# A change to a kernel

A Trainium2 kernel in raw Bass. Each change is traced through the code before it is run; then its result is given, and at the end why.

## The inputs

From the reference program:

~~~python
D_MODEL = 1024
BATCH = 1
SEQ = 512
DEPTH = 2
GRID_W = 64
CTX_LEN = 256
N_MIXERS = 2
GLA_HEADS = 4
GLA_DK = D_MODEL // 2
GLA_DV = D_MODEL
GLA_DK_HEAD = GLA_DK // GLA_HEADS
GLA_DV_HEAD = GLA_DV // GLA_HEADS
GLA_LOW_RANK = 16
GLA_GATE_NORM = 16.0
GLA_CHUNK = 64
ROPE_BASE = 10000.0
NA_HEADS = 16
NA_HEAD_DIM = D_MODEL // NA_HEADS
NA_KH = 8
NA_KW = 16
D_FF = 2816
CONV_W = 3
EPS = 1e-6
MLA_HEADS = 8
QK_NOPE_DIM = 64
QK_ROPE_DIM = 32
QK_HEAD_DIM = QK_NOPE_DIM + QK_ROPE_DIM
V_HEAD_DIM = 64
Q_LORA_RANK = 384
KV_LORA_RANK = 256
ROPE_THETA = 10000.0
Q_BLOCK = 128
RWKV_HEAD_DIM = 64
RWKV_HEADS = 4
RWKV_WIDTH = RWKV_HEADS * RWKV_HEAD_DIM
DECAY_LORA = 64
AAA_LORA = 64
GATE_LORA = 128
MV_LORA = 32
GN_EPS = 64e-5
CONV_WIDTH = 256
CONV_K = 3
D_FF_2 = 4 * D_MODEL
N_BRANCH = 3
NORM_EPS = 1e-6
GATE_COLS = N_BRANCH * D_MODEL
MLA_COLS = Q_LORA_RANK + KV_LORA_RANK + QK_ROPE_DIM
RWKV_COLS = 3 * RWKV_WIDTH + DECAY_LORA + AAA_LORA + GATE_LORA
def setup_inputs(seed=0):
    out = dict(first_inputs(seed))
    for name, value in second_inputs(seed + 1).items():
        if name != "x":
            out[name + "_2"] = value
    return out
def setup_inputs(seed=0):
    import zlib
    import numpy as np
    out = dict(_drawn_inputs(seed))
    spreads = {}
    factors = {'norm1_g': 4.235,
     'norm2_g': 4.04,
     'ffn_conv_b': 6.329,
     'gla_a_b': 3.822,
     'gla_norm_g': 7.955,
     'na_rpb': 8.0,
     'mla_q_a_norm_2': 8.0,
     'mla_kv_a_norm_2': 6.423,
     'mla_q_norm_2': 8.0,
     'mla_k_norm_2': 8.0,
     'rwkv_w2_2': 5.763,
     'rwkv_a0_2': 4.202,
     'rwkv_k_k_2': 2.858,
     'rwkv_k_a_2': 2.706,
     'rwkv_ln_w_2': 3.156,
     'rwkv_ln_b_2': 8.0,
     'rwkv_v_mu_2': 3.514,
     'rwkv_v0_2': 7.405}
    for name, (base, spread) in spreads.items():
        noise = np.random.default_rng([zlib.crc32(name.encode()), seed]).standard_normal(out[name].shape)
        drawn = base * np.exp(spread * noise) if base else spread * noise
        out[name] = __import__('jax').numpy.asarray(drawn.astype(out[name].dtype))
    for name, factor in factors.items():
        out[name] = (out[name] * factor).astype(out[name].dtype)
    return out
~~~

## The kernel

This version passes the check below. Parts that the changes do not touch are left out, as marked.

~~~python
import itertools
import numpy as np
import concourse.bass as bass
import concourse.mybir as mybir
F32 = mybir.dt.float32
I32 = mybir.dt.int32
FR = mybir.dt.float32r
ALU = mybir.AluOpType
ACT = mybir.ActivationFunctionType
AX = mybir.AxisListType
D = 1024
TL, TC = 512, 256
TA = TL + TC
NEG = -1e30
HG = 4
CH = 128
# ... lines 17 to 28 left out
    at, out = 0, {}
# ... lines 30 to 37 left out
    at, out = 0, {}
# ... lines 39 to 42 left out
def bc(ap, axis, n):
    dims = [list(x) for x in ap.ap]
    dims.insert(axis, [0, n])
    return bass.AP(ap.tensor, ap.offset, dims)
# ... lines 47 to 52 left out
    def at(self, *key):
        if not key or key[0] is None:
            return None, 0
        if not self.sem:
            return None, 0
        return self.sem[key[0]], self.count[key]
# ... lines 59 to 64 left out
    def then_inc(self, sem, by):
        return self
class Port:
# ... lines 68 to 82 left out
    def wait_ge(self, sem, n):
        if sem is None or n <= self.seen.get(sem.name, 0):
            return
        self.seen[sem.name] = n
        if self.eng is not None:
            self.eng.wait_ge(sem, n)
# ... lines 89 to 97 left out
    def mm(self, o, l, r, start, stop):
        return self.eng.matmul(o, lhsT=l, rhs=r, start=start, stop=stop) if self.eng else Nothing()
# ... lines 100 to 103 left out
    def f(self, o, i, func, bias=0.0, scale=1.0, total=None):
        self.behind()
        return self.eng.activation(o, i, func, bias=bias, scale=scale, accum_out=total) if self.eng else Nothing()
    def tt(self, o, a, b, op):
        self.behind()
        return self.eng.tensor_tensor(o, a, b, op) if self.eng else Nothing()
    def ts(self, o, a, s1, s2, op0, op1):
        self.behind()
        if self.eng is None:
            return Nothing()
        return self.eng.tensor_scalar(o, a, s1, s2, op0, op1) if s2 is not None else self.eng.tensor_scalar(o, a, s1, None, op0)
    def stt(self, o, a, s, b, op0, op1):
        self.behind()
        return self.eng.scalar_tensor_tensor(out=o, in0=a, scalar=s, in1=b, op0=op0, op1=op1) if self.eng else Nothing()
# ... lines 118 to 123 left out
    def recip(self, o, i):
        self.behind()
        return self.eng.reciprocal(o, i) if self.eng else Nothing()
# ... lines 127 to 150 left out
        self.ev, self.PS, self.ids, self.size, self.freed, self.i = ev, PS, ids, size, freed, 0
# ... lines 152 to 155 left out
        before = []
# ... lines 157 to 161 left out
def program(nc, T, out, ctx):
    ev = Events()
    at = ev.at
# ... lines 165 to 171 left out
    Xt = ctx.enter_context(nc.sbuf_tensor("Xt", [128, 8 * TA], F32))
    SV = ctx.enter_context(nc.sbuf_tensor("SV", [128, NV], F32))
    MODt = ctx.enter_context(nc.sbuf_tensor("MODt", [128, 2 * 96], F32))
    AT = ctx.enter_context(nc.sbuf_tensor("AT", [128, 4 * 16], F32))
    KC = ctx.enter_context(nc.sbuf_tensor("KC", [128, 128 * 3], F32))
# ... lines 177 to 179 left out
    NBt = ctx.enter_context(nc.sbuf_tensor("NBt", [128, 2 * TA + 2 * TL], F32))
# ... lines 181 to 187 left out
    scr = ctx.enter_context(nc.sbuf_tensor("scr", [128, SCR], F32))
    def one_pass(name, o, n):
        return nc.alloc_sbuf_tensor_at(name, [128, n], FR, offset=at_ + 4 * o)
    FF = [one_pass("ffn_h", 0, 16 * TA), one_pass("ffn_g", 16 * TA, 16 * TA), one_pass("ffn_w", 32 * TA, 4 * 2048)]
    GF = [one_pass(n, 8 * TA + o, m) for n, o, m in (("mrg_m", 16 * TL, 8 * TL), ("mrg_n", 8 * TL, 8 * TL))]
    PF = [one_pass("mix_h", 16 * TA, 8 * TA), one_pass("mix_l", 8 * TA, 8 * TA)]
    NF = [one_pass("na_h", 0, 8 * TA), one_pass("na_l", 8 * TA + 4096, 8 * TA), one_pass("na_w", 8 * TA + 10240, 6144)]
# ... lines 195 to 197 left out
    X = Xt[:, :].rearrange("p (k t) -> p k t", k=8)
    H = Ht[:, :].rearrange("p (k t) -> p k t", k=8)
    ident, ones, bd64 = KC[:, 0:128], KC[:, 128:256], KC[:, 256:384]
    acc, rstd = NBt[:, 0:TA], NBt[:, TA:2 * TA]
    sqt = [NBt[:, 2 * TA + i * TL:2 * TA + i * TL + TL] for i in range(2)]
    MOD = [MODt[:, 96 * i:96 * i + 96].rearrange("p (n s) -> p n s", s=2) for i in range(2)]
# ... lines 204 to 207 left out
    LAT, CTX, LOW = (TC, TL), (0, TC), (0, TL)
    def like(x, o):
        return x if len(o.shape) == 2 else x.rearrange("p (a b) -> p a b", a=o.shape[1])
    def V(name, j=0, n=1):
        o, _ = VS[name]
        return SV[:, o + j:o + j + n]
# ... lines 214 to 224 left out
    def psum(*key):
        b, size = ev.bank.get(key, (0, 1))
        return PS[:, 512 * b:512 * (b + size)]
    def stream(sp, key, freed, parts):
        i = turn["slot"] % NSLOT
        turn["slot"] += 1
        before = turn["used"].get(i)
# ... lines 232 to 236 left out
        for W, k0, nk, c0, cw in parts:
            v = ring[:, o:o + nk * cw].rearrange("p (k c) -> p k c", k=nk)
            src = W[k0 * 128:(k0 + nk) * 128, c0:c0 + cw].rearrange("(k p) c -> p k c", p=128)
# ... lines 240 to 242 left out
    def loaded(*key):
        return at(f"w{ev.slot.get(key, 0)}_in", *key)
    def slot(key, *parts):
        o, got = ev.slot.get(key, 0) * SLOT, []
        for nk, cw in parts:
# ... lines 248 to 250 left out
    def raw(key, n):
        o = ev.slot.get(key, 0) * SLOT
        return ring[:, o:o + n]
# ... lines 254 to 256 left out
    class Split:
        def __init__(self, name, specs, at_, n, done, size=SLOT):
# ... lines 259 to 270 left out
        def act(self, act, upto):
            for j in range(self.made["act"], min(upto, len(self.specs))):
                W, k0, nk, c0, cw = self.specs[j]
                act.wait_ge(*loaded(self.name, j))
                if j >= self.n:
                    act.wait_ge(*at(*self.done(j - self.n)))
                act.f(self.view(j, 0), raw((self.name, j), nk * cw), ACT.Copy).then_inc(*act.up("w_hi", self.name, j))
                self.made["act"] = j + 1
        def dve(self, dve, upto):
            for j in range(self.made["dve"], min(upto, len(self.specs))):
                W, k0, nk, c0, cw = self.specs[j]
                dve.wait_ge(*at("w_hi", self.name, j))
# ... lines 283 to 289 stand in the diff
        for t in range(nt):
            for s in range(len(segs)):
                o[t, s], before = ring_.take(*freed(t, s))
# ... lines 293 to 311 stand in the diff
    def square_act(act, st, n, s, seg, z):
        t0, tn = seg
        if n == 0:
            act.f(acc[:, t0:t0 + tn], X[:, n, t0:t0 + tn], ACT.Square, scale=1 / 32).then_inc(*act.up("sq", st, n, s))
        else:
            act.f(sqt[z][:, 0:tn], X[:, n, t0:t0 + tn], ACT.Square, scale=1 / 32).then_inc(*act.up("sq", st, n, s))
    def square_add(e, name, st, n, s, seg, z):
        t0, tn = seg
        e.wait_ge(*at("sq", st, n, s))
        e.tt(acc[:, t0:t0 + tn], acc[:, t0:t0 + tn], sqt[z][:, 0:tn], ALU.add).then_inc(*e.up(name, st, n, s))
    def chunked(z, n):
        return z[:, 0:128 * n].rearrange("p (c t) -> p c t", c=n)
    def rs_at(seg):
        return rs8[:, seg[0] // 128:(seg[0] + seg[1]) // 128]
    def sums_pe(pe, o, src, n):
        for c in range(n):
            t = pe.mm(o[:, 2 * c:2 * c + 2], src[:, 128 * c:128 * c + 128], ones[:, 0:2], True, True)
        return t
    def sums_of(o, n):
        return o[:, 0:2 * n].rearrange("p (c w) -> p c w", w=2)[:, :, 0]
    def rstd_pe(pe, rg, st, segs, names):
        for s, (t0, tn) in enumerate(segs):
            o, before = rg.take("rs_v", st, s, 0)
            emptied(pe, before)
            pe.wait_ge(*at("ones"))
            pe.wait_ge(*at(names[s], st, 7, s))
            sums_pe(pe, o, acc[:, t0:t0 + tn], tn // 128).then_inc(*pe.up("rs_full", st, s))
    def rows_pe(pe, rg, st, segs):
        for s, (t0, tn) in enumerate(segs):
            o, before = rg.take("nx", st, 7, s)
            emptied(pe, before)
            pe.wait_ge(*at("rs_v", st, s, 2))
            pe.mm(o[:, 0:tn], ones, rstd[:, t0:t0 + tn], True, True).then_inc(*pe.up("rs_full", st, s, "row"))
    def rstd_dve(dve, st, segs):
        for s, seg in enumerate(segs):
# ... lines 347 to 350 left out
        for s, seg in enumerate(segs):
# ... lines 352 to 354 left out
    def rstd_act(act, st, segs):
        for s, seg in enumerate(segs):
            act.wait_ge(*at("rs_v", st, s, 1))
            act.f(rs_at(seg), rs_at(seg), ACT.Sqrt).then_inc(*act.up("rstd", st, s))
    def rstd_of(st, s, tn):
        return psum("nx", st, 7, s)[:, 0:tn]
    def norm_dve(dve, st, segs, gain, shift, lo):
        late, z = [], 0
        def low():
            k, s, y = late.pop(0)
            hi_, lo_ = lo(k, *segs[s])
            y = like(y, lo_)
            hi_ = hi_ if len(hi_.shape) == len(lo_.shape) else like(hi_, lo_)
# ... lines 368 to 372 left out
        for k in range(8):
            for s, (t0, tn) in enumerate(segs):
# ... lines 375 to 377 left out
                dve.stt(y, X[:, k, t0:t0 + tn], gain(k, s), rstd_of(st, s, tn), ALU.mult,
                        ALU.mult).then_inc(*dve.up("nx", st, k, s))
# ... lines 380 to 384 left out
    def norm_act(act, st, segs, shift, hi):
        z = 0
        for k in range(8):
            for s, (t0, tn) in enumerate(segs):
                act.wait_ge(*at("nx", st, k, s))
                o, y = hi(k, t0, tn)[0], sqt[z % 2][:, 0:tn]
                y = like(y, o)
                z += 1
                if shift is not None:
# ... lines 394 to 399 stand in the diff
    def ada_sp(sp, i, g0, g1):
        for g in range(g0, g1):
            for half in range(2):
                stream(sp, ("ada", i, g, half), ("ada_pe", "ada_full", i, g, half), [(T["ada_w"][i], 4 * half, 4, g * 512, 512)])
            for _ in range(6):
                yield
    def ada_pe(pe, rg, i, g0, g1):
        for g in range(g0, g1):
# ... lines 408 to 410 left out
            for half in range(2):
                v, = slot(("ada", i, g, half), (4, 512))
                pe.wait_ge(*loaded("ada", i, g, half))
# ... lines 414 to 457 left out
    O = ga(8 * TA).rearrange("p (k t) -> p k t", k=8)
# ... lines 459 to 463 left out
    QK = [ga(2 * TA).rearrange("p (w t) -> p w t", w=2) for _ in range(2)]
# ... lines 465 to 476 left out
    S = [[ga(256), ga(256)], [ga(256), ga(256)]]
# ... lines 478 to 482 left out
    LC = (LAT, CTX)
# ... lines 484 to 522 left out
    def gla_plan():
        steps, got = gla_steps(), []
        for n, lane_a, lane_b in G_SEGS:
# ... lines 526 to 531 left out
            for m, c in enumerate(front):
# ... lines 533 to 540 left out
                na = 0
# ... lines 542 to 586 left out
    def gla_sp(sp):
# ... lines 588 to 592 left out
        W = T["gla_w_in"][0]
# ... lines 594 to 624 left out
        for half in range(2):
            load_mod(0, half)
        run(gla_run(lambda k: idles(LEV + 2), lambda k: idles(6), lambda h: idles(3), lambda h: tile("qk", h, 22), lambda h: tile("v", h, 13),
                    lambda h: idles(22), lambda h: idles(3), lambda h: idles(14), lambda h: tile("finish", h, 23), mods))
    def gla_pe(pe):
        rg = banks(range(8))
# ... lines 631 to 635 left out
        for s, (t0, tn) in enumerate(LC):
# ... lines 637 to 692 left out
        def ready(h):
            for _ in range(3):
                yield
# ... lines 696 to 855 left out
        for part, _ in enumerate(gla_run(levels, chunks, inputs, qk, v, gates, ready, back, finish, mods)):
# ... lines 857 to 868 left out
        gain, shift = ada_gain(0, 0, [0, 1])
# ... lines 870 to 937 left out
        def ready(h):
            for _ in range(3):
                yield
# ... lines 941 to 1024 left out
        gain, shift = ada_gain(0, 0, [0, 1])
# ... lines 1026 to 1030 left out
        for s, (t0, tn) in enumerate(LC):
# ... lines 1032 to 1077 left out
        def ready(h):
            dve.wait_ge(*at("decay_exp", "kde", h, 1))
            dve.wait_ge(*at("gla_made", "g_in", h, 1, 1))
            dve.tt(kd(h, 1), QK[h % 2][:, 1, :], kd(h, 1), ALU.mult).then_inc(*dve.up("decay", "kd", h, 1))
            for _ in range(3):
                yield
# ... lines 1084 to 1216 left out
    def gla_pool(pool):
        for n in range(1, 8):
            square_add(pool, "ss_p", "g", n, 1, CTX, 1)
        def qk(h):
# ... lines 1221 to 1238 left out
        def ready(h):
# ... lines 1240 to 1252 left out
        def levels(k):
            h, seg = g_items[k]
            qk = QK[h % 2]
# ... lines 1256 to 1278 left out
    FW = 32 * TA + 4 * SLOT - 8 * TA
    fac = [scr[:, FW + z * TA:FW + z * TA + TA] for z in range(2)]
    f_col = [0, 1]
    def ffn_groups(i):
        got = [("out", 0, 2 * n, 8) for n in range(4)]
        for f0, nf in FCUTS:
# ... lines 1285 to 1291 left out
        for what, f0, n, nk in ffn_groups(i):
# ... lines 1293 to 1301 left out
    def ffn_segs(i):
        return (LAT, CTX) if i == 0 else (LAT,)
# ... lines 1304 to 1317 left out
    Hs = lambda k, t0, tn: ff_at(FF[0], k, t0, tn)
    Gs = lambda k, t0, tn: ff_at(FF[1], k, t0, tn)
    def freed_by(i, j, what, f0, n):
        st = f"f{i}"
        if what in ("out", "down"):
            return lambda t, s: ("x", st, what, f0, n + t, s)
        if what == "gate":
            return lambda t, s: ("cv", st, f0 + n + t, s)
        return lambda t, s: ("gv", st, f0 + n + t, s)
    def ffn_sp(sp, i):
# ... lines 1328 to 1347 stand in the diff
        split.act(act, 1)
        for k in range(8):
# ... lines 1350 to 1396 stand in the diff
                squares(j, what, f0, n, "na" if i == 0 else "fin")
        if i:
            m_in_act(act, 0, 1)
        act.end(st)
    def j_down(i, f0):
        return [j for j, g in enumerate(ffn_groups(i)) if g[0] == "down" and g[1] < f0][-1]
    def j_value(i):
        return [j for j, g in enumerate(ffn_groups(i)) if g[0] == "value"][-1]
    def ffn_dve(dve, i):
        st, segs, split = f"f{i}", ffn_segs(i), ffn_split(i)
        dve.after("gla" if i == 0 else "na")
        split.dve(dve, 1)
        for k in range(8):
            for s, (t0, tn) in enumerate(segs):
                hi, lo = mix_at(i, k, t0, tn)
                dve.wait_ge(*at("mix_hi", i, k, s))
# ... lines 1413 to 1455 stand in the diff
    naa = Arena()
    NO = naa(8 * TL).rearrange("p (k t) -> p k t", k=8)
# ... lines 1458 to 1460 left out
    VX = [naa(9 * 128).rearrange("p (c e) -> p c e", c=9) for _ in range(2)]
    Pm = [naa(1024).rearrange("p (h t) -> p h t", h=2) for _ in range(2)]
# ... lines 1463 to 1468 stand in the diff
    NKEY = (0, 64, 192, 256)
    V_AT = [TC + 128 * c for c in range(4)] + [TC + 64 + 128 * c for c in range(3)] + [0, 128]
# ... lines 1471 to 1476 stand in the diff
        for it, (tl, m) in enumerate(na_work):
            if m == 0:
                bg = project(tl + 1)
            spread(it)
# ... lines 1481 to 1494 left out
    def na_sp(sp):
        W = T["na_w_qkv"][0]
        todo = [(p, tl) for tl in range(8) for p in ("qk", "v")]
# ... lines 1498 to 1509 left out
        def scores(it):
            if it < 3:
                sp.after("f0")
            else:
                sp.wait_ge(*at("na_max", "n_mx", it - 3, 1))
            sp.dma(nbias[it % 3], T["na_bias"][it]).then_inc(*sp.up(f"ld_bias{it % 3}", it))
# ... lines 1516 to 1523 stand in the diff
        def three(o, wh, wl, c, k):
            pe.mm(o, wh[:, k, :], nhh[:, k, c], k == 0, False)
            pe.mm(o, wh[:, k, :], nhl[:, k, c], False, False)
            return pe.mm(o, wl[:, k, :], nhh[:, k, c], False, k == 7)
        def product(tl, name, full, wh, wl, t0, tn, per, between=None):
            o, before = cur["rg"].take("na_made", *name)
            emptied(pe, before)
            for k in range(8):
                pe.wait_ge(*at("nl", "na", k, int(t0 == 0)))
                t = three(o[:, 0:tn], wh, wl, slice(t0, t0 + tn), k)
                if k == 7:
                    t.then_inc(*pe.up("na_in_full", *full))
# ... lines 1536 to 1539 left out
        def turned(tl, groups):
            pe.wait_ge(*at("na_made", "n_vt", tl, 1))
            for g in groups:
                o, before = cur["rg"].take("na_made", "n_vx", tl, g)
                emptied(pe, before)
                for c in range(3):
# ... lines 1546 to 1555 stand in the diff
                return
            pe.wait_ge(*at("na_lo", "qk", tl))
# ... lines 1558 to 1564 stand in the diff
        def scores(it):
            tl, m = na_work[it]
            u = tl % 2
# ... lines 1568 to 1571 left out
            pe.wait_ge(*at("na_made", "n_in", tl, 2))
# ... lines 1573 to 1585 left out
        def values(it):
# ... lines 1587 to 1592 left out
            pe.wait_ge(*at("na_made", "n_vx", tl, 2))
# ... lines 1594 to 1598 left out
        pe.end("na")
    def na_act(act):
        act.after("f0")
# ... lines 1602 to 1613 stand in the diff
            if tl:
                act.wait_ge(*at("na_in_full", "nvx_full", tl - 1, 2))
            act.f(VT[:, t0:t0 + tn], psum("na_made", "n_vt", tl, s)[:, 0:tn], ACT.Copy).then_inc(*act.up("na_made", "n_vt", tl, s))
        def turned(tl, groups):
            for g in groups:
                act.wait_ge(*at("na_in_full", "nvx_full", tl, g))
                if tl >= 2:
                    act.wait_ge(*at("no_full", 4 * (tl - 2) + 3))
# ... lines 1622 to 1628 stand in the diff
                turned(tl - 1, (0, 1))
            if tl == 8:
                yield
                turned(tl - 1, (2,))
                yield
                return
            for (what, j, (t0, tn)), n in zip(NQK, (4, 4, 2)):
# ... lines 1636 to 1640 left out
                act.wait_ge(*at("na_in_full", "n_full", tl, j))
                if tl >= 2:
                    act.wait_ge(*at("ns_full", 4 * (tl - 2) + 3))
                act.f(QT[tl % 2] if what == "q" else KTt[tl % 2][:, t0:t0 + tn], psum("na_made", "n_in", tl, j)[:, 0:tn], ACT.Copy,
                      scale=64 ** -0.5 if what == "q" else 1.0).then_inc(*act.up("na_made", "n_in", tl, j))
# ... lines 1646 to 1651 left out
        def scores(it):
# ... lines 1653 to 1657 left out
            for hf in range(2):
                act.f(Pm[z][:, hf, :], o[:, 512 * hf:512 * hf + 512], ACT.Exp, bias=nst[z][:, 2 + hf:3 + hf],
                      total=nst[z][:, 4 + hf:5 + hf]).then_inc(*(act.up("n_ex", it) if hf else act.up("n_ex")))
        na_turns(project, idle, scores, idle, idle, ahead=True)
# ... lines 1662 to 1669 stand in the diff
            dve.wait_ge(*at("ns_full", it))
            dve.wait_ge(*at(f"ld_bias{it % 3}", it))
# ... lines 1672 to 1674 left out
            dve.ts(nst[z][:, 2:4], nst[z][:, 0:2], -1.0, None, ALU.mult, None).then_inc(*dve.up("na_max", "n_mx", it, 2))
        def spread(it):
            z = it % 2
            dve.wait_ge(*at("n_ex", it))
            dve.recip(nst[z][:, 4:6], nst[z][:, 4:6]).then_inc(*dve.up("n_sc"))
            for hf in range(2):
                dve.ts(Pm[z][:, hf, :], Pm[z][:, hf, :], nst[z][:, 4 + hf:5 + hf], None, ALU.mult, None).then_inc(*dve.up("n_sc", it, hf))
# ... lines 1682 to 1694 left out
    def na_parts(k, t0, tn):
        return [by_cols(z[:, k, t0:t0 + tn]) if t0 else z[:, k, t0:t0 + tn] for z in (nhh, nhl)]
    def na_pool(pool):
        pool.after("f0")
        def split_pool(p, tl):
            o, n = (0, 2048) if p == "qk" else (4096, 1024)
            hi, lo = NF[2][:, o:o + n], NF[2][:, o + n:o + 2 * n]
            pool.wait_ge(*at("na_hi", p, tl))
            for c in range(0, n, 512):
# ... lines 1704 to 1714 stand in the diff
            yield from idles(5)
        na_turns(project, idle, idle, idle, idle)
        pool.end("na")
    r_sum, q_sum = acc[:, TC:TA], rstd[:, TC:TA]
    def final_pe(pe):
        rg = banks(range(4, 8))
        for j, (x, name) in enumerate(((r_sum, ("ss_p", "fin", 7, 0)), (q_sum, ("ssg", 7)))):
# ... lines 1722 to 1724 left out
            sums_pe(pe, o, x, 4).then_inc(*pe.up("fin_full", j))
        for j, x in enumerate((r_sum, q_sum)):
# ... lines 1727 to 1729 left out
            pe.mm(o, ones, x, True, True).then_inc(*pe.up("fin_full", j, "row"))
    def final_dve(dve):
# ... lines 1732 to 1744 left out
        for k in range(9):
# ... lines 1746 to 1749 left out
            if k:
                hi, lo = h2_at(k - 1)
# ... lines 1752 to 1779 left out
    def tile_pe(pe, l, o, n, key, turns):
        wl, wh = halved(n, *key)
        pe.wait_ge(*at("t_lo", *key))
        for k in range(8):
            hi, lo = h2_at(k)
# ... lines 1785 to 1815 left out
    sa.at = a_at
# ... lines 1817 to 1836 left out
    def mla_turns(front, pair, spread, scores, flip, values, side, ahead=False):
# ... lines 1838 to 1862 left out
    def mla_sp(sp, l):
        W = T["w_in"][l]
        for j, (k0, nk) in enumerate(M_CUT):
            stream(sp, ("m_in", l, j), ("mla_in_full", "mi_k", l, j) if j < 2 else ("mla_in_full", "mi_full", l, M_ORDER[-1]), [(W, k0, nk, 3072, 672)])
        cv = lambda j: stream(sp, ("cv", l, j), ("cv_full", l, j), [(W, 0, 8, 4768 + 128 * j, 128)])
# ... lines 1868 to 1919 left out
    def merge_dve(dve, l, gate, first, early=0, behind=0):
# ... lines 1921 to 1942 left out
        rg = banks(range(8))
# ... lines 1944 to 2059 left out
            def take(self, *key):
                return cur["side"].take(*key)
# ... lines 2062 to 2065 left out
                for t in tile_pe(pe, l, o, 1024, ("cv", l, j), True):
# ... lines 2067 to 2078 left out
        k0, nk = M_CUT[j]
        o = ev.slot.get(("m_in", l, j), 0) * SLOT
        return [z.rearrange("p (k c) -> p k c", k=nk) for z in (ringr[:, o:o + 672 * nk], m_hi_at(l, j))]
    def m_in_act(act, l, j):
        act.wait_ge(*loaded("m_in", l, j))
        act.wait_ge(*(at(*last_up(0)) if l else at("pr_full", "f1", j_value(1), 1, 0)))
        act.f(m_hi_at(l, j), raw(("m_in", l, j), 672 * M_CUT[j][1]), ACT.Copy).then_inc(*act.up("t_hi", "m_in", l, j))
    def m_in_pool(pool, l, j):
        wl, wh = m_in_parts(l, j)
        nk = M_CUT[j][1]
# ... lines 2089 to 2179 left out
        src = a
        for cc in (c1, c2, c3):
# ... lines 2182 to 2257 left out
        def spread(it):
            z = it % 2
            dve.wait_ge(*at("m_ex", l, it))
            dve.recip(mst[z][:, 4:6], mst[z][:, 4:6]).then_inc(*dve.up("m_dg"))
            if it >= 2:
                dve.wait_ge(*at("mt_full", l, it - 2))
            dve.tt(mdg[z], bc(ident, 1, 2), bc(mst[z][:, 4:6], 2, 128), ALU.mult).then_inc(*dve.up("m_dg", l, it))
# ... lines 2265 to 2319 left out
    ra.at = s_base + 8 * TL
    C = ra(8 * 513).rearrange("p (k t) -> p k t", k=8)
# ... lines 2322 to 2333 left out
    bon, cc, Dm = C[:, 0:2, 0:TL], C[:, 2:4, 0:TL], C[:, 4:6, 0:TL]
# ... lines 2335 to 2347 left out
    LL, LT = w4(sk), w4(lt)
# ... lines 2349 to 2352 left out
    M = C[:, 7, 0:128].rearrange("p (k v) -> p k v", k=2)
# ... lines 2354 to 2386 left out
        rg = banks(range(8))
# ... lines 2388 to 2572 left out
        rg = turn["rg8"] = banks(range(8))
# ... lines 2574 to 2578 left out
        o, before = rg.take("rw_normed", "yv", l, 0)
# ... lines 2580 to 2841 left out
    row = acc[:, 0:TL]
# ... lines 2843 to 2851 left out
        specs = []
        for what, q, n in q_groups():
# ... lines 2854 to 2862 left out
        return ("pr_full", f"q{l}", q_groups().index(("up", 3, 3)), 1, 0)
    def tail_sp(sp, l):
        split = q_split(l)
# ... lines 2866 to 2873 left out
        rg, split = turn["rg8"], q_split(l)
        for j, (what, q, n) in enumerate(q_groups()):
# ... lines 2876 to 2898 left out
        split = turn["q_split"]
        act.wait_ge(*at("rw_normed", "yv", l, 1))
        act.f(y_r, y_r, ACT.Sqrt).then_inc(*act.up("rw_made", "yv_rs", l))
        for j, (what, q, n) in enumerate(q_groups()):
# ... lines 2903 to 2934 left out
        split = turn["q_split"]
# ... lines 2936 to 2944 left out
        for j, (what, q, n) in enumerate(q_groups()):
# ... lines 2946 to 2978 left out
        for st2 in (f"p{l}", "a1")[:2 - l]:
# ... lines 2980 to 3057 left out
        turn.update(freed={}, slot=0, used={})
# ... lines 3059 to 3101 left out
    half = 64
# ... lines 3103 to 3119 left out
    st, le = i[:, None] < i[None, :], i[:, None] <= i[None, :]
    put("rw_m", np.concatenate([st, le, st, le], 1))
    lo = i[:, None] > i[None, :]
# ... lines 3123 to 3169 left out
        first = np.clip(q // 8 - 8, 0, 48)
# ... lines 3171 to 3198 left out
~~~

## The check

Each version is built for the chip and then run in the instruction-level simulator with its race detector on. The run must end, and the outputs must be finite and agree with the reference within bounds. A version can fail by a data race, a semaphore race, a deadlock, NaN or inf, wrong values, a read of memory that it has not written, or a refusal by the build. The simulator fills memory that was never written with NaN and refuses most reads of bytes that still belong to an earlier tile. The race detector takes semaphore waits and drains, with what follows from them, as order. Queue order serves between TensorE's matmuls and transposes, except in the row-tile case below; on another engine it does not order a compute instruction's write after an earlier compute instruction's read, whatever the distance. It also counts as data races, when nothing orders them, two engines on one PSUM bank and 32-partition quadrant, reads included; two matmuls from different row tiles of one tiling mode into one bank and quadrant; and two Pool instructions in which different Q7 cores both read or both write the same 16 partitions, the cores being counted from each operand's start partition. A wait on an engine's compute instruction covers its earlier compute instructions. Most reads of SBUF or PSUM bytes last written under another tensor's name are refused, padding included.

## Change 1, to the kernel above

~~~diff
--- before.py
+++ after.py
@@ -283,7 +283,7 @@
                 dve.tt(self.view(j, 1), raw((self.name, j), nk * cw), self.view(j, 0).bitcast(F32),
                        ALU.subtract).then_inc(*dve.up("w_lo", self.name, j))
                 self.made["dve"] = j + 1
-    def products(pe, ring_, split, j, nk, segs, src, ready, full, freed, half=None):
+    def products(pe, ring_, split, j, nk, segs, src, ready, full, freed, half=None, apart=None):
         wh, wl = split.tiles(j)
         nt = wh.shape[2] // 128
         o = {}
@@ -293,19 +293,29 @@
                 for x in before:
                     pe.wait_ge(*at(*x))
         pe.wait_ge(*at("w_lo", split.name, j))
-        for k in range(nk):
-            if half and 2 * k == nk:
-                half()
-            for t in range(nt):
-                c = slice(128 * t, 128 * t + 128)
-                for s, (t0, tn) in enumerate(segs):
-                    hi, lo = src(k, t0, tn)
-                    pe.wait_ge(*at(*ready(k, s)))
-                    pe.mm(o[t, s][:, 0:tn], wh[:, k, c], hi, k == 0, False)
-                    pe.mm(like(o[t, s][:, 0:tn], lo), wh[:, k, c], lo, False, False)
-                    i = pe.mm(o[t, s][:, 0:tn], wl[:, k, c], hi, False, k == nk - 1)
-                    if k == nk - 1:
-                        i.then_inc(*pe.up("pr_full", *full(t, s)))
+        def step(k, t, s):
+            c, (t0, tn) = slice(128 * t, 128 * t + 128), segs[s]
+            hi, lo = src(k, t0, tn)
+            pe.wait_ge(*at(*ready(k, s)))
+            pe.mm(o[t, s][:, 0:tn], wh[:, k, c], hi, k == 0, False)
+            pe.mm(like(o[t, s][:, 0:tn], lo), wh[:, k, c], lo, False, False)
+            i = pe.mm(o[t, s][:, 0:tn], wl[:, k, c], hi, False, k == nk - 1)
+            if k == nk - 1:
+                i.then_inc(*pe.up("pr_full", *full(t, s)))
+        if apart is None:
+            for k in range(nk):
+                if half and 2 * k == nk:
+                    half()
+                for t in range(nt):
+                    for s in range(len(segs)):
+                        step(k, t, s)
+            return
+        for s in range(len(segs)):
+            for k in range(nk):
+                if (s, k) in apart:
+                    apart[s, k]()
+                for t in range(nt):
+                    step(k, t, s)
     def emptied(pe, before):
         for x in before:
             pe.wait_ge(*at(*x))
@@ -394,6 +404,62 @@
                     act.f(o, y, ACT.Identity, bias=shift(k, s)).then_inc(*act.up("nh", st, k, s))
                 else:
                     act.f(o, y, ACT.Copy).then_inc(*act.up("nh", st, k, s))
+    def sums_seg(pe, rg, st, s, name):
+        t0, tn = LC[s]
+        o, before = rg.take("rs_v", st, s, 0)
+        emptied(pe, before)
+        pe.wait_ge(*at("ones"))
+        pe.wait_ge(*at(name, st, 7, s))
+        sums_pe(pe, o, acc[:, t0:t0 + tn], tn // 128).then_inc(*pe.up("rs_full", st, s))
+    def rows_seg(pe, rg, st, s):
+        t0, tn = LC[s]
+        o, before = rg.take("nx", st, 7, s)
+        emptied(pe, before)
+        pe.wait_ge(*at("rs_v", st, s, 2))
+        pe.mm(o[:, 0:tn], ones, rstd[:, t0:t0 + tn], True, True).then_inc(*pe.up("rs_full", st, s, "row"))
+    N_ORDER = [(k, 0) for k in range(8)] + [(k, 1) for k in range(8)]
+    def norm2_dve(dve, st, gain, shift, lo):
+        late = []
+        def low():
+            k, s, y = late.pop(0)
+            hi_, lo_ = lo(k, *LC[s])
+            y = like(y, lo_)
+            dve.wait_ge(*at("nh", st, k, s))
+            dve.stt(lo_, y, shift(k, s), hi_.bitcast(F32), ALU.add, ALU.subtract).then_inc(*dve.up("nl", st, k, s))
+        def root(s):
+            n = LC[s][1] // 128
+            dve.wait_ge(*at("rs_full", st, s))
+            dve.ts(rs_at(LC[s]), sums_of(psum("rs_v", st, s, 0), n), 1e-6, None, ALU.add, None).then_inc(*dve.up("rs_v", st, s, 0))
+            dve.recip(rs_at(LC[s]), rs_at(LC[s])).then_inc(*dve.up("rs_v", st, s, 1))
+        def spread(s):
+            t0, tn = LC[s]
+            dve.wait_ge(*at("rstd", st, s))
+            dve.tt(chunked(rstd[:, t0:], tn // 128), bc(ident, 1, tn // 128), bc(rs_at(LC[s]), 2, 128), ALU.mult).then_inc(*dve.up("rs_v", st, s, 2))
+        root(0)
+        spread(0)
+        for z, (k, s) in enumerate(N_ORDER):
+            t0, tn = LC[s]
+            if (k, s) == (2, 0):
+                root(1)
+            elif (k, s) == (4, 0):
+                spread(1)
+            dve.wait_ge(*at("rs_full", st, s, "row"))
+            y = sqt[z % 2][:, 0:tn]
+            dve.stt(y, X[:, k, t0:t0 + tn], gain(k, s), rstd_of(st, s, tn), ALU.mult, ALU.mult).then_inc(*dve.up("nx", st, k, s))
+            if late:
+                low()
+            late.append((k, s, y))
+        low()
+    def norm2_act(act, st, shift, hi):
+        rstd_act(act, st, LC[0:1])
+        for z, (k, s) in enumerate(N_ORDER):
+            t0, tn = LC[s]
+            if (k, s) == (2, 0):
+                act.wait_ge(*at("rs_v", st, 1, 1))
+                act.f(rs_at(CTX), rs_at(CTX), ACT.Sqrt).then_inc(*act.up("rstd", st, 1))
+            act.wait_ge(*at("nx", st, k, s))
+            o = hi(k, t0, tn)[0]
+            act.f(o, like(sqt[z % 2][:, 0:tn], o), ACT.Identity, bias=shift(k, s)).then_inc(*act.up("nh", st, k, s))
     def ada_gain(i, half, col):
         return (lambda k, s: GN[2 * i + half][:, k, col[s]:col[s] + 1],
                 lambda k, s: MOD[i][:, 24 * half + k, col[s]:col[s] + 1])
@@ -1328,20 +1394,38 @@
         split = ffn_split(i)
         for j in range(len(split.specs)):
             split.load(sp, j)
+    def ffn_ends(i, what, f0, n):
+        return i == 0 and n == 6 and (what == "out" or what == "down" and f0 == 16)
+    def ffn_parts(i, what, f0, n):
+        segs = range(len(ffn_segs(i)))
+        if i == 0 and what == "gate" and f0 + n == 0 or ffn_ends(i, what, f0, n):
+            return [(t, s) for s in segs for t in range(2)]
+        return [(t, s) for t in range(2) for s in segs]
+    SQ = [(n, s) for n in range(1, 6) for s in range(2)] + [(6, 0), (7, 0), (6, 1), (7, 1)]
+    def sq_added(i, st, n, s):
+        return "ss_v" if i == 0 and (n, s) == (7, 0) else "ss_p", st, n, s
     def ffn_pe(pe, i):
         st, segs, rg, split = f"f{i}", ffn_segs(i), banks(range(8)), ffn_split(i)
         for j, (what, f0, n, nk) in enumerate(ffn_groups(i)):
+            apart = None
             if what == "gate" and f0 + n == 0:
-                rstd_pe(pe, rg, st, segs, ("ss_p", "ss_p"))
-                rows_pe(pe, rg, st, segs)
+                if i:
+                    rstd_pe(pe, rg, st, segs, ("ss_p", "ss_p"))
+                    rows_pe(pe, rg, st, segs)
+                else:
+                    sums_seg(pe, rg, st, 0, "ss_v")
+                    rows_seg(pe, rg, st, 0)
+                    sums_seg(pe, rg, st, 1, "ss_p")
+                    apart = {(0, 5): lambda: rows_seg(pe, rg, st, 1)}
+            elif ffn_ends(i, what, f0, n):
+                apart = {}
             src, ready = {"out": (lambda k, t0, tn: mix_at(i, k, t0, tn), lambda k, s: ("mix_lo", i, k, s)),
                           "down": (Gs, lambda k, s: ("g_lo", st, f0 + k, s))}.get(
                               what, (Hs, lambda k, s: ("nl", st, k, s)))
-            products(pe, rg, split, j, nk, segs, src, ready, lambda t, s: (st, j, t, s), freed_by(i, j, what, f0, n))
+            products(pe, rg, split, j, nk, segs, src, ready, lambda t, s: (st, j, t, s), freed_by(i, j, what, f0, n), apart=apart)
         pe.end(st)
     def x_squares(i, n, s):
-        m = (n - 1) * len(ffn_segs(i)) + s
-        return m % 2
+        return (n - 1 if i else SQ.index((n, s))) % 2
     def ffn_act(act, i):
         st, segs, split = f"f{i}", ffn_segs(i), ffn_split(i)
         act.after("gla" if i == 0 else "na")
@@ -1350,47 +1434,54 @@
             for s, (t0, tn) in enumerate(segs):
                 act.f(mix_at(i, k, t0, tn)[0], o_at(i, k, t0, tn), ACT.Copy).then_inc(*act.up("mix_hi", i, k, s))
         def squares(j, what, f0, n, st2):
-            for t in range(2):
-                for s, seg in enumerate(segs):
-                    act.wait_ge(*at("x", st, what, f0, n + t, s))
-                    k, z = n + t, x_squares(i, n + t, s)
-                    if st2 == "fin":
-                        c = rstd[:, seg[0]:seg[0] + seg[1]] if k == 0 else sqt[0]
-                        if k >= 2:
-                            act.wait_ge(*at("ssg", k - 1))
-                        act.f(c, X[:, k, seg[0]:seg[0] + seg[1]], ACT.Square, scale=V("final_g", k)).then_inc(*act.up("sqg", k))
-                        if k >= 2:
-                            act.wait_ge(*at("ss_p", st2, k - 1, s))
-                        square_act(act, st2, k, s, seg, 1)
-                        continue
-                    m = (k - 1) * len(segs) + s - 2
-                    if m >= 0:
-                        act.wait_ge(*at("ss_p", st2, m // len(segs) + 1, m % len(segs)))
-                    square_act(act, st2, k, s, seg, z)
+            for t, s in ffn_parts(i, what, f0, n):
+                seg, k = segs[s], n + t
+                act.wait_ge(*at("x", st, what, f0, k, s))
+                if st2 == "fin":
+                    c = rstd[:, seg[0]:seg[0] + seg[1]] if k == 0 else sqt[0]
+                    if k >= 2:
+                        act.wait_ge(*at("ssg", k - 1))
+                    act.f(c, X[:, k, seg[0]:seg[0] + seg[1]], ACT.Square, scale=V("final_g", k)).then_inc(*act.up("sqg", k))
+                    if k >= 2:
+                        act.wait_ge(*at("ss_p", st2, k - 1, s))
+                    square_act(act, st2, k, s, seg, 1)
+                    continue
+                if i and k > 2:
+                    act.wait_ge(*at("ss_p", st2, k - 2, s))
+                elif not i and k and SQ.index((k, s)) >= 2:
+                    act.wait_ge(*at(*sq_added(i, st2, *SQ[SQ.index((k, s)) - 2])))
+                square_act(act, st2, k, s, seg, x_squares(i, k, s) if k else 0)
         for j, (what, f0, n, nk) in enumerate(ffn_groups(i)):
             if what == "gate" and f0 + n == 0:
-                rstd_act(act, st, segs)
-                norm_act(act, st, segs, ada_gain(i, 1, f_col)[1], Hs)
-            if i and j == len(split.specs) - 3:
-                m_in_act(act, 0, 0)
+                if i:
+                    rstd_act(act, st, segs)
+                    norm_act(act, st, segs, ada_gain(i, 1, f_col)[1], Hs)
+                else:
+                    norm2_act(act, st, ada_gain(i, 1, f_col)[1], Hs)
+            if j == len(split.specs) - 3:
+                if i:
+                    m_in_act(act, 0, 0)
+                else:
+                    na_first_act(act, "qk")
+            elif j == len(split.specs) - 2 and i == 0:
+                na_first_act(act, "v")
             split.act(act, j + 2)
-            for t in range(2):
-                for s, (t0, tn) in enumerate(segs):
-                    f = f0 + n + t
-                    c = fac[f % 2][:, t0:t0 + tn]
-                    if what == "gate":
-                        act.wait_ge(*at("pr_full", st, j, t, s))
-                        if f >= 2:
-                            act.wait_ge(*at("g_lo", st, f - 2, s))
-                        act.f(c, psum(*freed_by(i, j, what, f0, n)(t, s))[:, 0:tn], ACT.Identity, bias=V(f"conv_b{i}", f),
-                              scale=V(f"conv_w{i}_1", f)).then_inc(*act.up("cc", st, f, s))
-                        act.wait_ge(*at("cv", st, f, s))
-                        act.f(c, c, ACT.Silu).then_inc(*act.up("gs", st, f, s))
-                    elif what == "value":
-                        act.wait_ge(*at("gv", st, f, s))
-                        if f0:
-                            act.wait_ge(*at("pr_full", st, j_down(i, f0), 1, len(segs) - 1))
-                        act.f(Gs(n + t, t0, tn)[0], c, ACT.Copy).then_inc(*act.up("g_hi", st, f, s))
+            for t, s in ffn_parts(i, what, f0, n):
+                f, (t0, tn) = f0 + n + t, segs[s]
+                c = fac[f % 2][:, t0:t0 + tn]
+                if what == "gate":
+                    act.wait_ge(*at("pr_full", st, j, t, s))
+                    if f >= 2:
+                        act.wait_ge(*at("g_lo", st, f - 2, s))
+                    act.f(c, psum(*freed_by(i, j, what, f0, n)(t, s))[:, 0:tn], ACT.Identity, bias=V(f"conv_b{i}", f),
+                          scale=V(f"conv_w{i}_1", f)).then_inc(*act.up("cc", st, f, s))
+                    act.wait_ge(*at("cv", st, f, s))
+                    act.f(c, c, ACT.Silu).then_inc(*act.up("gs", st, f, s))
+                elif what == "value":
+                    act.wait_ge(*at("gv", st, f, s))
+                    if f0:
+                        act.wait_ge(*at("pr_full", st, j_down(i, f0), 1, len(segs) - 1))
+                    act.f(Gs(n + t, t0, tn)[0], c, ACT.Copy).then_inc(*act.up("g_hi", st, f, s))
             if what == "out":
                 squares(j, what, f0, n, st)
             elif what == "down" and f0 == 16:
@@ -1413,43 +1504,51 @@
                 dve.tt(lo, o_at(i, k, t0, tn), hi.bitcast(F32), ALU.subtract).then_inc(*dve.up("mix_lo", i, k, s))
         for j, (what, f0, n, nk) in enumerate(ffn_groups(i)):
             if what == "gate" and f0 + n == 0:
-                rstd_dve(dve, st, segs)
-                norm_dve(dve, st, segs, *ada_gain(i, 1, f_col), Hs)
+                if i:
+                    rstd_dve(dve, st, segs)
+                    norm_dve(dve, st, segs, *ada_gain(i, 1, f_col), Hs)
+                else:
+                    norm2_dve(dve, st, *ada_gain(i, 1, f_col), Hs)
             split.dve(dve, j + 2)
-            for t in range(2):
-                for s, (t0, tn) in enumerate(segs):
-                    f = f0 + n + t
-                    c, o = fac[f % 2][:, t0:t0 + tn], psum(*freed_by(i, j, what, f0, n)(t, s))[:, 0:tn]
-                    dve.wait_ge(*at("pr_full", st, j, t, s))
-                    if what == "gate":
-                        dve.wait_ge(*at("cc", st, f, s))
-                        dve.stt(c[:, 1:tn], o[:, 0:tn - 1], V(f"conv_w{i}_0", f), c[:, 1:tn], ALU.mult, ALU.add).then_inc(*dve.up("cv"))
-                        dve.stt(c[:, 0:tn - 1], o[:, 1:tn], V(f"conv_w{i}_2", f), c[:, 0:tn - 1], ALU.mult,
-                                ALU.add).then_inc(*dve.up("cv", st, f, s))
-                    elif what == "value":
-                        hi, lo = Gs(n + t, t0, tn)
-                        dve.wait_ge(*at("gs", st, f, s))
-                        dve.tt(c, c, o, ALU.mult).then_inc(*dve.up("gv", st, f, s))
-                        dve.wait_ge(*at("g_hi", st, f, s))
-                        dve.tt(lo, c, hi.bitcast(F32), ALU.subtract).then_inc(*dve.up("g_lo", st, f, s))
-                    else:
-                        k, x = n + t, X[:, n + t, t0:t0 + tn]
-                        gate = MOD[i][:, (16 if what == "out" else 40) + k, f_col[s]:f_col[s] + 1]
-                        dve.stt(x, o, gate, x, ALU.mult, ALU.add).then_inc(*dve.up("x", st, what, f0, k, s))
-                        if what == "down" and f0 == 16 and i:
-                            for m in (k - 1,) * (k > 1) + (k,) * (k == 7):
-                                c = rstd[:, t0:t0 + tn]
-                                dve.wait_ge(*at("sqg", m))
-                                dve.tt(c, c, sqt[0], ALU.add).then_inc(*dve.up("ssg", m))
+            for t, s in ffn_parts(i, what, f0, n):
+                f, (t0, tn) = f0 + n + t, segs[s]
+                c, o = fac[f % 2][:, t0:t0 + tn], psum(*freed_by(i, j, what, f0, n)(t, s))[:, 0:tn]
+                dve.wait_ge(*at("pr_full", st, j, t, s))
+                if what == "gate":
+                    dve.wait_ge(*at("cc", st, f, s))
+                    dve.stt(c[:, 1:tn], o[:, 0:tn - 1], V(f"conv_w{i}_0", f), c[:, 1:tn], ALU.mult, ALU.add).then_inc(*dve.up("cv"))
+                    dve.stt(c[:, 0:tn - 1], o[:, 1:tn], V(f"conv_w{i}_2", f), c[:, 0:tn - 1], ALU.mult,
+                            ALU.add).then_inc(*dve.up("cv", st, f, s))
+                elif what == "value":
+                    hi, lo = Gs(n + t, t0, tn)
+                    dve.wait_ge(*at("gs", st, f, s))
+                    dve.tt(c, c, o, ALU.mult).then_inc(*dve.up("gv", st, f, s))
+                    dve.wait_ge(*at("g_hi", st, f, s))
+                    dve.tt(lo, c, hi.bitcast(F32), ALU.subtract).then_inc(*dve.up("g_lo", st, f, s))
+                else:
+                    k, x = n + t, X[:, n + t, t0:t0 + tn]
+                    gate = MOD[i][:, (16 if what == "out" else 40) + k, f_col[s]:f_col[s] + 1]
+                    dve.stt(x, o, gate, x, ALU.mult, ALU.add).then_inc(*dve.up("x", st, what, f0, k, s))
+                    if what == "down" and f0 == 16 and i:
+                        for m in (k - 1,) * (k > 1) + (k,) * (k == 7):
+                            c = rstd[:, t0:t0 + tn]
+                            dve.wait_ge(*at("sqg", m))
+                            dve.tt(c, c, sqt[0], ALU.add).then_inc(*dve.up("ssg", m))
+            if ffn_ends(i, what, f0, n):
+                st2 = st if what == "out" else "na"
+                dve.wait_ge(*at("ss_p", st2, 6, 0))
+                square_add(dve, "ss_v", st2, 7, 0, LAT, x_squares(0, 7, 0))
         dve.end(st)
     def ffn_pool(pool, i):
         st, segs = f"f{i}", ffn_segs(i)
         for st2 in (st, "na" if i == 0 else "fin"):
-            for n in range(1, 8):
+            for n, s in SQ if i == 0 else [(n, 0) for n in range(1, 8)]:
                 if st2 == "fin" and n == 3:
                     m_in_pool(pool, 0, 0)
-                for s, seg in enumerate(segs):
-                    square_add(pool, "ss_p", st2, n, s, seg, 1 if st2 == "fin" else x_squares(i, n, s))
+                elif st2 == "na" and s == 0 and n in (3, 5):
+                    na_first_pool(pool, "qk" if n == 3 else "v")
+                if i or (n, s) != (7, 0):
+                    square_add(pool, "ss_p", st2, n, s, segs[s], 1 if st2 == "fin" else x_squares(i, n, s))
         if i:
             m_in_pool(pool, 0, 1)
         pool.end(st)
@@ -1463,6 +1562,7 @@
     PT = [naa(1024).rearrange("p (h c t) -> p h c t", h=2, c=4) for _ in range(2)]
     nst = [naa(6) for _ in range(2)]
     VT = naa(TA)
+    NA0 = {"qk": one_pass("na_w0", 8 * TA, 4096), "v": one_pass("na_v0", 8 * TA + 26624, 2048)}
     nhh, nhl = (z[:, :].rearrange("p (k t) -> p k t", k=8) for z in NF[:2])
     na_work = [(tl, m) for tl in range(8) for m in range(4)]
     NQK = (("q", 0, LAT), ("k", 1, LAT), ("k", 2, CTX))
@@ -1471,6 +1571,19 @@
     NV_OF = ((0, 1, 7, 8), (4, 5, 7, 8), (5, 6, 7, 8), (2, 3, 7, 8))
     by_rows = lambda z: z.rearrange("p (r c) -> p r c", r=8)
     by_cols = lambda z: z.rearrange("p (c r) -> p r c", r=8)
+    def na_first_act(act, p):
+        n = NA0[p].shape[1] // 2
+        act.wait_ge(*loaded("na" + p, 0))
+        act.wait_ge(*(at("pr_full", "f0", j_value(0), 1, 1) if p == "qk" else at("g_lo", "f0", 21, 1)))
+        act.f(NA0[p][:, 0:n], raw(("na" + p, 0), n), ACT.Copy).then_inc(*act.up("na_hi", p, 0))
+    def na_first_pool(pool, p):
+        n = NA0[p].shape[1] // 2
+        hi, lo = NA0[p][:, 0:n], NA0[p][:, n:2 * n]
+        pool.wait_ge(*at("na_hi", p, 0))
+        for c in range(0, n, 512):
+            cs = slice(c, c + 512)
+            pool.tt(lo[:, cs], raw(("na" + p, 0), n)[:, cs], hi[:, cs].bitcast(F32), ALU.subtract).then_inc(
+                *(pool.up("na_lo") if c + 512 < n else pool.up("na_lo", p, 0)))
     def na_turns(project, spread, scores, flip, values, ahead=False):
         run(project(0))
         scores(0)
@@ -1516,8 +1629,9 @@
         na_turns(project, idle, scores, idle, idle)
     def na_pe(pe):
         rg = banks(range(8))
-        rstd_pe(pe, rg, "na", LC, ("ss_p", "ss_p"))
-        rows_pe(pe, rg, "na", LC)
+        sums_seg(pe, rg, "na", 0, "ss_v")
+        rows_seg(pe, rg, "na", 0)
+        sums_seg(pe, rg, "na", 1, "ss_p")
         s_ring, o_ring = banks([0, 2], 2), banks([6])
         cur = {"rg": rg}
         w8 = lambda o, n: NF[2][:, o:o + n].rearrange("p (k c) -> p k c", k=8)
@@ -1546,10 +1660,34 @@
                     v = V_AT[3 * g + c]
                     t = pe.tr(o[:, c * 128:c * 128 + 128], VT[:, v:v + 128], ident)
                 t.then_inc(*pe.up("na_in_full", "nvx_full", tl, g))
+        def first():
+            part = lambda p, o: NA0[p][:, o:o + 1024].rearrange("p (k c) -> p k c", k=8)
+            wts = {"q": (part("qk", 0), part("qk", 2048)), "k": (part("qk", 1024), part("qk", 3072)), "v": (part("v", 0), part("v", 1024))}
+            for p in ("qk", "v"):
+                pe.wait_ge(*at("na_lo", p, 0))
+            for s, (t0, tn) in enumerate(LC):
+                todo = [("k", ("n_in", 0, 1 + s), ("n_full", 0, 1 + s)), ("v", ("n_vt", 0, s), ("nv_full", 0, s))]
+                if s == 0:
+                    todo.insert(0, ("q", ("n_in", 0, 0), ("n_full", 0, 0)))
+                o = {}
+                for what, name, full in todo:
+                    o[what], before = rg.take("na_made", *name)
+                    emptied(pe, before)
+                for k in range(8):
+                    if (k, s) == (5, 0):
+                        rows_seg(pe, rg, "na", 1)
+                    pe.wait_ge(*at("nl", "na", k, s))
+                    for what, name, full in todo:
+                        t = three(o[what][:, 0:tn], *wts[what], slice(t0, t0 + tn), k)
+                        if k == 7:
+                            t.then_inc(*pe.up("na_in_full", *full))
         def project(tl):
-            if tl:
-                turned(tl - 1, (0, 1))
-                yield
+            if tl == 0:
+                first()
+                yield
+                return
+            turned(tl - 1, (0, 1))
+            yield
             if tl == 8:
                 turned(tl - 1, (2,))
                 yield
@@ -1558,7 +1696,7 @@
             for (what, j, (t0, tn)), per in zip(NQK, (2, 2, 4)):
                 o_ = 0 if what == "q" else 1024
                 yield from product(tl, ("n_in", tl, j), ("n_full", tl, j), w8(o_, 1024), w8(2048 + o_, 1024), t0, tn, per,
-                                   (lambda: turned(tl - 1, (2,))) if tl and what == "q" else None)
+                                   (lambda: turned(tl - 1, (2,))) if what == "q" else None)
             pe.wait_ge(*at("na_lo", "v", tl))
             for s, (t0, tn) in enumerate(LC):
                 yield from product(tl, ("n_vt", tl, s), ("nv_full", tl, s), w8(4096, 1024), w8(5120, 1024), t0, tn, (2, 8)[s])
@@ -1602,12 +1740,10 @@
         def split_act(p, tl):
             o, n = (0, 2048) if p == "qk" else (4096, 1024)
             act.wait_ge(*loaded("na" + p, tl))
-            if tl:
+            if tl > 1:
                 act.wait_ge(*(at("na_in_full", "n_full", tl - 1, 2) if p == "qk" else at("na_in_full", "nv_full", tl - 1, 1)))
             act.f(NF[2][:, o:o + n], raw(("na" + p, tl), n), ACT.Copy).then_inc(*act.up("na_hi", p, tl))
-        rstd_act(act, "na", LC)
-        split_act("qk", 0)
-        norm_act(act, "na", LC, ada_gain(1, 0, f_col)[1], na_parts)
+        norm2_act(act, "na", ada_gain(1, 0, f_col)[1], na_parts)
         def values_in(tl, s):
             t0, tn = LC[s]
             act.wait_ge(*at("na_in_full", "nv_full", tl, s))
@@ -1622,7 +1758,7 @@
                 act.f(VX[tl % 2][:, 3 * g:3 * g + 3, :], psum("na_made", "n_vx", tl, g)[:, 0:384].rearrange("p (c e) -> p c e", c=3),
                       ACT.Copy).then_inc(*act.up("na_made", "n_vx", tl, g))
         def project(tl):
-            if tl < 8:
+            if 0 < tl < 8:
                 split_act("v", tl)
             if tl:
                 yield
@@ -1662,8 +1798,7 @@
         act.end("na")
     def na_dve(dve):
         dve.after("f0")
-        rstd_dve(dve, "na", LC)
-        norm_dve(dve, "na", LC, *ada_gain(1, 0, f_col), na_parts)
+        norm2_dve(dve, "na", *ada_gain(1, 0, f_col), na_parts)
         def scores(it):
             z = it % 2
             o = psum("n_pt", it, 1)
@@ -1704,11 +1839,11 @@
                 cs = slice(c, c + 512)
                 pool.tt(lo[:, cs], raw(("na" + p, tl), n)[:, cs], hi[:, cs].bitcast(F32), ALU.subtract).then_inc(
                     *(pool.up("na_lo") if c + 512 < n else pool.up("na_lo", p, tl)))
-        split_pool("qk", 0)
         def project(tl):
             if tl == 8:
                 return
-            split_pool("v", tl)
+            if tl:
+                split_pool("v", tl)
             yield from idles(11)
             if tl < 7:
                 split_pool("qk", tl + 1)
~~~

### Trace

1. The hunks, in order.
- `products` gains `apart`: the same matmuls, run segment by segment when it is set.
- New `sums_seg`, `rows_seg`, `norm2_dve`, `norm2_act`: per-segment sums and row broadcasts, touching `acc`, `rs8`, `rstd`, `sqt` and semaphores `rs_v`, `rs_full`, `rstd`, `nx`, `nh`, `nl`.
- `ffn_pe`/`ffn_act`/`ffn_dve`/`ffn_pool`: new order `SQ`; add (7,0) moves from Pool to DVE under `ss_v`; `ffn_parts` reorders the last group.
- `NA0`, `na_first_act`, `na_first_pool`: the first attention weights are split inside f0 into two new aliases.
- `na_pe` gets `first()`, taking q, k and v together; `na_act`, `na_dve`, `na_pool` drop their tile-0 splits.

2. `products` with `apart`. For f0's last "out" group, `apart = {}`: s=0 runs k=0..7 with t=0,1, then s=1. Each bank still starts at k==0 and stops at k == nk-1. The `pr_full` increments come in the order (0,0),(1,0),(0,1),(1,1). `ffn_parts` gives ACT and DVE that order through `ffn_ends`. For the first gate group, `f0 + n == 0` selects the same order. The orders agree, so this closes.

3. Does the new chain deadlock? PE issues sums 0, rows 0, sums 1, then products for s=0, with rows 1 at (0,5). DVE issues `root(1)` before its k=2 product and `spread(1)` before k=4. ACT takes the second `Sqrt` before its own (2,0) item, after `rs_v` 1 is up. PE at k=4 needs `nl` (4,0), which DVE issues in its k=5 turn, and no row of segment 1 is needed for that. No cycle appears.

4. `NA0["qk"]` covers floats 8*TA = 6144 to 10240 from `at_`. That lies in `ffn_h` (0 to 12288), last read by f0's value products. `na_first_act` waits for `at("pr_full", "f0", j_value(0), 1, 1)`, the last increment of the last value group, whose order is t outer and s inner. PE is done with those bytes, so the overwrite is ordered.

5. `NA0["v"]` covers 32768 to 34816, just past `ffn_w` (24576 + 8192 = 32768). `fac` may lie there. ACT waits for `g_lo` of f=21, s=1, the last DVE read of `fac`, itself after ACT's `g_hi`. Against the attention arena (`VT`, `nbias`), the deciding allocation lines are left out, so that overlap stays open.

6. The squares in f0's last "out" group. `SQ` has ten entries for n=1..5, then (6,0) at 10, (7,0) at 11, (6,1) at 12, (7,1) at 13. By `SQ.index((n, s)) % 2`, (6,0) uses `sqt[0]`, (7,0) `sqt[1]`, (6,1) `sqt[0]`, (7,1) `sqt[1]`. Before overwriting, ACT waits for the add two entries back: (6,1) waits for `ss_p` (6,0), and (7,1) waits for `ss_v` (7,0). Between the square writes and the adds this is sound. DVE waits for `ss_p` (6,0) before its own add on the latent half of `acc`, so that half is ordered too.

7. Who reads `sqt` last? Pool runs (6,0), skips (7,0), then runs (6,1) reading `sqt[0][:, 0:256]` and (7,1) reading `sqt[1][:, 0:256]`. Those signal `ss_p` (6,1) and (7,1).

8. Who writes `sqt` next? In `norm2_dve`, z=0 is `(0, 0)`: `y = sqt[z % 2][:, 0:tn]` is `sqt[0][:, 0:512]`, written by `dve.stt(y, X...)`. z=1 writes `sqt[1][:, 0:512]`. Is either ordered after Pool's reads in step 7? The waits before z=0 are these:
- `root(0)` waits `rs_full` of segment 0. PE's `sums_seg(pe, rg, st, 0, "ss_v")` waits for `ss_v` (7,0), a DVE add, behind which stands only `ss_p` (6,0).
- `spread(0)` waits `rstd`. ACT's `rstd_act` comes after its squares (6,1) and (7,1), which orders ACT's writes of `sqt`. ACT waited only for `ss_p` (6,0) and `ss_v` (7,0), not for Pool's adds of those squares.
- `rs_full` row 0 comes from `rows_seg(pe, rg, st, 0)`, which waits `rs_v` 2 from DVE and a bank freed by DVE.

9. Could PE's wait for Pool's (7,1) help? It is in `sums_seg(pe, rg, st, 1, "ss_p")`, issued after `rows_seg` of segment 0. The count DVE waits for is the one recorded at row 0, before the sums of segment 1 raise `rs_full` again, so it does not imply that later PE instruction. DVE first waits for segment 1 in `root(1)`, called at `(k, s) == (2, 0)`, i.e. after z=0 and z=1 have written. From z=2 on the reuse is safe.

10. Could `behind()` or queue order close it? Pool and DVE are different engines with their own queues; the Trainium skill states that engines run in parallel and synchronise only through semaphores. `behind()` is called on DVE's own port, and nothing printed ties it to Pool's adds. The removed path had the order: `rstd_pe` waited for `ss_p` (7, s) of both segments before `rows_pe` issued any row, so the first normalised product followed every Pool add.

11. The same shape recurs at the start of attention: `sums_seg` 0 on `ss_v`, `rows_seg` 0, then `sums_seg` 1 on `ss_p`. There `dve.after("f0")` stands first; whether it covers Pool depends on lines left out. In f0's own middle no such fence intervenes between the "out" group and `norm2_dve`.

12. PSUM in `first()`: takes run sums 0, rows 0, sums 1, q, k, v, rows 1, then k and v for the context: nine over eight banks. The ninth reuses the bank of `rs_v` 0, long emptied by `root(0)`, and `emptied` waits on it. No bank conflict is visible.

13. Weighing: the waits, banks and aliases that can be checked hold. The write of `sqt[0]` by DVE at z=0 against Pool's read for (6,1), and `sqt[1]` at z=1 against (7,1), have no semaphore path between them in any schedule. They stand in f0, ahead of anything open in attention. The forecast is a data race there.

Verdict before the run: it fails with a data race (chance of passing: 6 in 100).

### Result

The version failed with a data race.

~~~text
RaceCondition: Single-core race (core 0)
WRITE(NBt) without proper synchronization with prior op READ(NBt) which is Pool instruction #128, but this WRITE is only synchronized with Pool instructions through #127.
Prior Instruction I-33497 :  PL TensorTensor wait:S[ss_p]>=18 out=[dt.float32@NBt_set:[[2560, 128], [1, 256]]] in=[dt.float32@NBt_set:[[2560, 128], [1, 256]], dt.float32@NBt_set+1536:[[2560, 128], [1, 256]]] op=AluOpType.add  update:S[ss_p]++1
Current Instruction I-26999 : DVE TensorScalarPtr wait:S[rs_v]>=9 out=[dt.float32@NBt_set+1536:[[2560, 128], [1, 512]]] in=[dt.float32@Xt_set+256:[[6144, 128], [1, 512]], dt.float32@AT_set+16:[[64, 128], [1, 1]], dt.float32@PS_set+512:[[4096, 128], [1, 512]]] op0=AluOpType.mult reverse0=False op1=AluOpType.mult reverse1=False apply_transpose=False is_tensor_scalar_addr=False is_scalar_tensor_tensor=True is_tensor_tensor_scan=False negate_second_output=False  update:S[nx]++1
~~~

## Trying a fix

Steps 7 to 9 found this. `S[ss_p]>=18` is Pool's wait: 7 adds of `gla_pool` plus 11 of f0, so the reader is add (6,1). `S[rs_v]>=9` is DVE's, on its first write of `sqt[0]`, at `NBt_set+1536`. `norm2_dve` must wait before each buffer's first write.

~~~diff
--- before.py
+++ after.py
@@ -446,4 +446,6 @@
             dve.wait_ge(*at("rs_full", st, s, "row"))
             y = sqt[z % 2][:, 0:tn]
+            if z < 2:
+                dve.wait_ge(*at("ss_p", st, 6 + z, 1))
             dve.stt(y, X[:, k, t0:t0 + tn], gain(k, s), rstd_of(st, s, tn), ALU.mult, ALU.mult).then_inc(*dve.up("nx", st, k, s))
             if late:
~~~

DVE now waits for Pool's (6,1) before `sqt[0]` and (7,1) before `sqt[1]` in f0. No cycle arises: both adds need only squares whose `x` updates DVE has already issued, and the sums of segment 0 stay on `ss_v`. No count or space changes. The remaining risk is a second fault that this one hid: `NA0["v"]` against the attention arena or the bias loads, whose allocation lines are left out. Chance of passing: 80 in 100.

The patched version passed the check.

The run confirms that two waits in `norm2_dve` clear the reported race and that no second fault trips this check; the patched version was not run on a chip. The patch cures the fault, giving up only DVE's first two products running beside Pool's last adds. The forecast's argument against a cycle leaves out one wait: ACT's square (7,1) also waits for DVE's `ss_v` (7,0). DVE issues that add before `norm2_dve`, so no cycle follows. The helper also serves attention, where no run tested the wait alone.

## Why change 1 failed

A scratch buffer may be written again by another engine only when that write is ordered after its last reader, directly or through other waits; a wait that leads only to the writer of the old data is not enough. The check takes waits, drains and what follows from them as order. Before the change `rstd_pe` gave that order: it waited for `ss_p` (7, s) of both segments before `rows_pe` issued any row.

A chip could be harmed too: the Trainium skill says engines synchronise only through semaphores, so DVE may overwrite squares that Pool has yet to add (not run).

The trace in hindsight. Steps 7 to 9 decided it: they name the reported pair and show why the wait for Pool's last add comes too late.

Step 1 is false in a detail: "`na_act`, `na_dve`, `na_pool` drop their tile-0 splits". `na_dve` had no split; it replaces `rstd_dve` and `norm_dve` with `norm2_dve`. The same step says that `ffn_parts` reorders the last group; it reorders f0's last "out" group, its first gate group and its last "down" group.

Steps 5 and 11 rest on left-out lines, the arena allocation and what `dve.after("f0")` covers. The patched version's pass shows that the overlap doubted in step 5 trips nothing in this check. The added lines stand in `norm2_dve`, which also serves the start of attention; whether a wait was needed there is not shown. The second pair of step 13, `sqt[1]`, is covered by the same lines; no message named it.

To carry over. When a norm is split so that one segment starts before the other's sum is finished, check every scratch buffer the two segments share: the first new write to each must be ordered after the other segment's last reader of it, by a wait, an explicit drain or what follows from them. Here the old joint wait gave that order implicitly.
